# A change to a kernel

A Trainium2 kernel in Tile. Each change is traced through the code before it is run; then its result is given, and at the end why.

## The reference

~~~python
import jax, jax.numpy as jnp
from jax import lax
import numpy as np
D_MODEL = 2048
BATCH = 1
SEQ = 512
DEPTH = 1
CHUNK = 64
D_MIX = D_MODEL
D_A = D_MIX // 2
D_B = D_MIX - D_A
GROUP_DIM = 64
N_GROUPS_A = D_A // GROUP_DIM
N_GROUPS_B = D_B // GROUP_DIM
CONV_A_WIDTH = 3
CONV_B_WIDTH = 31
D_IN = 3 * D_A + 2 * D_B
D_FF = 4 * D_MODEL
EPS = 1e-6
kernel_name = "hybrid_shortconv_conformer_conv_block"
def rms_norm(x, gain):
    xf = x.astype(jnp.float32)
    y = xf * lax.rsqrt(jnp.mean(xf * xf, axis=-1, keepdims=True) + EPS)
    return (y * gain.astype(jnp.float32)).astype(x.dtype)
def layer_norm(x, gain, bias):
    xf = x.astype(jnp.float32)
    mu = jnp.mean(xf, axis=-1, keepdims=True)
    var = jnp.mean(jnp.square(xf - mu), axis=-1, keepdims=True)
    y = (xf - mu) * lax.rsqrt(var + EPS)
    return (y * gain.astype(jnp.float32) + bias.astype(jnp.float32)).astype(x.dtype)
def causal_dwconv(u, w):
    k, c = w.shape
    return lax.conv_general_dilated(
        u, w[:, None, :].astype(u.dtype),
        window_strides=(1,),
        padding=[(k - 1, 0)],
        dimension_numbers=("NWC", "WIO", "NWC"),
        feature_group_count=c,
    )
def setup_inputs(seed: int = 0) -> dict:
    key = jax.random.key(seed)
    ks = jax.random.split(key, 16)
    f32 = jnp.float32
    def normal(k, shape, scale):
        return jax.random.normal(k, shape, f32) * scale
    def gain(k, n):
        return jnp.ones((DEPTH, n), f32) + normal(k, (DEPTH, n), 0.02)
    return {
        "x": normal(ks[0], (BATCH, SEQ, D_MODEL), 1.0),
        "mix_pre_gain": gain(ks[1], D_MODEL),
        "w_in": normal(ks[2], (DEPTH, D_MODEL, D_IN), D_MODEL ** -0.5),
        "conv_a_w": normal(ks[3], (DEPTH, CONV_A_WIDTH, D_A), CONV_A_WIDTH ** -0.5),
        "conv_b_w": normal(ks[4], (DEPTH, CONV_B_WIDTH, D_B), CONV_B_WIDTH ** -0.5),
        "conv_b_bias": normal(ks[5], (DEPTH, D_B), 0.02),
        "ln_b_gain": gain(ks[6], D_B),
        "ln_b_bias": normal(ks[7], (DEPTH, D_B), 0.02),
        "w_out": normal(ks[8], (DEPTH, D_MIX, D_MODEL), D_MIX ** -0.5),
        "mix_post_gain": gain(ks[9], D_MODEL),
        "mlp_pre_gain": gain(ks[10], D_MODEL),
        "w_up": normal(ks[11], (DEPTH, D_MODEL, D_FF), D_MODEL ** -0.5),
        "w_down": normal(ks[12], (DEPTH, D_FF, D_MODEL), D_FF ** -0.5),
        "mlp_post_gain": gain(ks[13], D_MODEL),
    }
def reference(x, mix_pre_gain, w_in, conv_a_w, conv_b_w, conv_b_bias, ln_b_gain,
              ln_b_bias, w_out, mix_post_gain, mlp_pre_gain, w_up, w_down,
              mlp_post_gain):
    h = x
    for l in range(DEPTH):
        u = rms_norm(h, mix_pre_gain[l])
        p = jnp.einsum("bsd,de->bse", u, w_in[l])
        b_gate, c_gate, v_a, val_b, gate_b = jnp.split(
            p, [D_A, 2 * D_A, 3 * D_A, 3 * D_A + D_B], axis=-1)
        y_a = b_gate * causal_dwconv(c_gate * v_a, conv_a_w[l])
        g = val_b * jax.nn.sigmoid(gate_b)
        g = causal_dwconv(g, conv_b_w[l]) + conv_b_bias[l].astype(g.dtype)
        y_b = jax.nn.silu(layer_norm(g, ln_b_gain[l], ln_b_bias[l]))
        mixed = jnp.concatenate([y_a, y_b], axis=-1)
        o = jnp.einsum("bse,ed->bsd", mixed, w_out[l])
        h = h + rms_norm(o, mix_post_gain[l])
        m = rms_norm(h, mlp_pre_gain[l])
        z = jnp.square(jax.nn.relu(jnp.einsum("bsd,df->bsf", m, w_up[l])))
        z = jnp.einsum("bsf,fd->bsd", z, w_down[l])
        h = h + rms_norm(z, mlp_post_gain[l])
    return h
_drawn_inputs = setup_inputs
def setup_inputs(seed=0):
    import zlib
    import numpy as np
    out = dict(_drawn_inputs(seed))
    spreads = {}
    factors = {'conv_b_bias': 3.24,
     'ln_b_gain': 5.826,
     'ln_b_bias': 7.285,
     'mix_post_gain': 3.732,
     'mlp_pre_gain': 13.362,
     'mlp_post_gain': 17.156}
    for name, (base, spread) in spreads.items():
        noise = np.random.default_rng([zlib.crc32(name.encode()), seed]).standard_normal(out[name].shape)
        drawn = base * np.exp(spread * noise) if base else spread * noise
        out[name] = __import__('jax').numpy.asarray(drawn.astype(out[name].dtype))
    for name, factor in factors.items():
        out[name] = (out[name] * factor).astype(out[name].dtype)
    return out
~~~

## The kernel

This version passes the check below.

~~~python
from collections import deque
from contextlib import ExitStack
import concourse.bass as bass
import concourse.tile as tile
from concourse import mybir
from concourse._compat import with_exitstack
F32 = mybir.dt.float32
F32R = mybir.dt.float32r
AF = mybir.ActivationFunctionType
ALU = mybir.AluOpType
P = 128
S = 512
TOK = S // 2
D = 2048
DA = 1024
FF = 8192
EPS = 1e-6
KT = D // P
HALF = KT // 2
WCOLS = HALF * P
TAPS_A = 3
TAPS_B = 31
NB = DA // P
N_UP = FF // P
CHUNK = HALF
N_CHUNK = N_UP // CHUNK
START = 4
UP_PLAIN = 8
MT_B, MT_C, MT_V, MT_VAL, MT_GATE = (i * NB for i in range(5))
_PAR = {}
_at = 0
for _name, _n in (
    ("mix_pre_gain", KT),
    ("conv_a_w", TAPS_A * NB),
    ("conv_b_w", TAPS_B * NB),
    ("conv_b_bias", NB),
    ("ln_b_gain", NB),
    ("ln_b_bias", NB),
    ("mix_post_gain", KT),
    ("mlp_pre_gain", KT),
    ("mlp_post_gain", KT),
):
    _PAR[_name] = _at
    _at += _n
N_PAR = _at
@with_exitstack
def encoder_block(ctx: ExitStack, tc: tile.TileContext, x, par, w_in, w_out, w_up, w_down, out):
    nc = tc.nc
    pool = lambda name, bufs, **kw: ctx.enter_context(tc.tile_pool(name=name, bufs=bufs, **kw))
    const = pool("const", 1)
    stats = pool("stats", 2)
    tmp = pool("tmp", 9)
    raws = pool("raws", 6)
    slots = pool("slots", 42)
    psum = pool("psum", 7, space=bass.MemoryType.PSUM)
    psum_stat = pool("psum_stat", 1, space=bass.MemoryType.PSUM)
    dram = pool("dram", 1, space=bass.MemoryType.DRAM)
    ctx.enter_context(tc.manual_schedule())
    serial = iter(range(1 << 20))
    new = lambda p, shape, dt, tag: p.tile(shape, dt, name=f"{tag}_{next(serial)}", tag=tag)
    scratch = lambda cols=S: new(tmp, [P, cols], F32, "tmp")
    slot = lambda shape, dt=F32: new(slots, shape, dt, "slot")
    bank = lambda cols=S: new(psum, [P, cols], F32, "bank")
    par_sb = const.tile([P, N_PAR], F32, name="par_sb")
    nc.scalar.dma_start(par_sb[:, :KT], par[:, :KT])
    col = lambda name, i: par_sb[:, _PAR[name] + i : _PAR[name] + i + 1]
    ones = const.tile([P, P], F32, name="ones")
    nc.gpsimd.memset(ones, 1.0)
    eps = const.tile([P, 1], F32, name="eps")
    nc.gpsimd.memset(eps, EPS)
    def split(value, hi, lo, gain=None):
        if gain is None:
            nc.scalar.activation(hi, value, AF.Copy)
            nc.vector.tensor_tensor(lo, value, hi.bitcast(F32), op=ALU.subtract)
        else:
            nc.scalar.activation(hi, value, AF.Copy, scale=gain)
            nc.vector.scalar_tensor_tensor(
                out=lo, in0=value, scalar=gain, in1=hi.bitcast(F32), op0=ALU.mult, op1=ALU.subtract
            )
    def split_pair(value, gain=None):
        t = slot([P, 2, S], F32R)
        split(value, t[:, 0, :], t[:, 1, :], gain)
        return t
    class Stationary:
        def __init__(self):
            self.ahead = 1
            self.sources, self.raw, self.jobs, self.high, self.parts = [], [], [], [], []
            self.taken = 0
        def source(self, ap):
            self.sources.append(ap)
            return len(self.sources) - 1
        def load(self, upto):
            while len(self.raw) < min(upto, len(self.sources)):
                t = new(raws, [P, WCOLS], F32, "raw")
                nc.sync.dma_start(t, self.sources[len(self.raw)])
                self.raw.append(t)
        def get(self, n):
            self.load(n + 1)
            return self.raw[n]
        def pieces(self, count):
            assert not self.raw and not self.parts
            for n in range(count):
                self.raw.append(new(raws, [P, WCOLS], F32, "raw"))
                self.high.append(None)
                self.parts.append((slot([P, WCOLS], F32R), slot([P, WCOLS], F32R)))
            raw, parts = list(self.raw), list(self.parts)
            def load(i):
                c = slice(i * 2 * P, (i + 1) * 2 * P)
                for n in range(count):
                    nc.sync.dma_start(raw[n][:, c], self.sources[n][:, c])
            def cut(i):
                c = slice(i * 2 * P, (i + 1) * 2 * P)
                for n in range(count):
                    split(raw[n][:, c], *(t[:, c] for t in parts[n]))
            return load, cut
        def plain(self, ap):
            n = self.source(ap)
            self.jobs.append((lambda: self.get(n), n + 1))
        def strassen(self, l11, l12, l21, l22):
            n11, n21, n22, n12 = (self.source(a) for a in (l11, l21, l22, l12))
            s = {}
            def add(name, a, b, op=ALU.subtract):
                s[name] = slot([P, WCOLS])
                nc.vector.tensor_tensor(s[name], a, b, op=op)
            def p1():
                return self.get(n11)
            def p6():
                add("s1", self.get(n21), self.get(n22), ALU.add)
                add("s2", s["s1"], self.get(n11))
                return s["s2"]
            def p5():
                return s["s1"]
            def p2():
                return self.get(n12)
            def p7():
                add("s3", self.get(n11), self.get(n21))
                return s["s3"]
            def p4():
                add("s4", self.get(n12), s["s2"])
                return self.get(n22)
            def p3():
                return s["s4"]
            first = n11
            self.jobs += [
                (p1, 0), (p6, 0), (p5, 0), (p2, 0), (p7, first + 2), (p4, first + 4), (p3, first + 4)
            ]
        def prepare(self, upto):
            upto = min(upto, len(self.jobs))
            while len(self.parts) < upto:
                while len(self.high) < min(len(self.parts) + 2, len(self.jobs)):
                    value = self.jobs[len(self.high)][0]()
                    hi = slot([P, WCOLS], F32R)
                    nc.scalar.activation(hi, value, AF.Copy)
                    self.high.append((value, hi))
                value, hi = self.high[len(self.parts)]
                lo = slot([P, WCOLS], F32R)
                nc.vector.tensor_tensor(lo, value, hi.bitcast(F32), op=ALU.subtract)
                done = self.jobs[len(self.parts)][1]
                if done:
                    self.load(done + self.ahead)
                self.parts.append((hi, lo))
        def take(self, n, ahead):
            first = self.taken
            self.taken += n
            self.prepare(self.taken + ahead)
            got = self.parts[first : first + n]
            self.parts[first : first + n] = [None] * n
            return got
    W = Stationary()
    halves = lambda w: [w[:, h * WCOLS : (h + 1) * WCOLS] for h in range(2)]
    def plain_tiles(w, order, group=0):
        for h in range(2):
            for m in order[:group]:
                W.plain(halves(w[m])[h])
        for m in order[group:]:
            for h in halves(w[m]):
                W.plain(h)
    in_plan = [("b", j, m + j) for j in range(NB) for m in (MT_GATE, MT_VAL)]
    in_plan += [("a", j, m + j) for j in range(NB) for m in (MT_C, MT_V, MT_B)]
    plain_tiles(w_in, [m for _, _, m in in_plan], START)
    plain_tiles(w_out, list(range(KT)), START)
    plain_tiles(w_up, list(range(UP_PLAIN)), START)
    for m in range(UP_PLAIN, N_UP, 2):
        W.strassen(*halves(w_up[m]), *halves(w_up[m + 1]))
    for c in range(N_CHUNK - 1):
        for m in range(KT):
            W.plain(w_down[c, m])
    for _ in range(2):
        for m in range(KT):
            W.plain(w_down[N_CHUNK - 1, m])
    def products(ps, blocks, first=True, last=True):
        todo = []
        for (shi, slo), (mhi, mlo) in blocks:
            todo += [(shi, mlo), (slo, mhi)]
        todo += [(shi, mhi) for (shi, _), (mhi, _) in blocks]
        for n, (s, m) in enumerate(todo):
            nc.tensor.matmul(ps, s, m, start=first and n == 0, stop=last and n == len(todo) - 1)
    def block(part, b):
        return tuple(w[:, b * P : (b + 1) * P] for w in part)
    def both(pair, cols=slice(0, S)):
        return pair[:, 0, cols], pair[:, 1, cols]
    def full_tile(parts, moving):
        ps = bank()
        products(ps, [(block(parts[k // HALF], k % HALF), both(moving[k])) for k in range(KT)])
        return ps
    def k_major(n, make_moving):
        pss = [bank() for _ in range(n)]
        for k in range(KT):
            h, b = divmod(k, HALF)
            if b == 0:
                parts = W.take(n, 0)
            if HALF // 2 <= b and b - HALF // 2 < n:
                W.prepare(W.taken + b - HALF // 2 + 1)
            mhi, mlo = both(make_moving(k))
            for ps, part in zip(pss, parts):
                hi, lo = block(part, b)
                nc.tensor.matmul(ps, hi, mlo, start=k == 0, stop=False)
                nc.tensor.matmul(ps, lo, mhi, start=False, stop=False)
                nc.tensor.matmul(ps, hi, mhi, start=False, stop=k == KT - 1)
        return pss
    def column_sums(tiles, cols=S):
        ps = new(psum_stat, [P, S], F32, "sums")
        for n, t in enumerate(tiles):
            nc.tensor.matmul(ps[:, :cols], ones, t, start=n == 0, stop=n == len(tiles) - 1)
        return ps[:, :cols]
    def inverse_root(ps, count, cols=S):
        y, v = scratch(cols), scratch(cols)
        nc.scalar.activation(y, ps, AF.Abs_reciprocal_sqrt, scale=1.0 / count, bias=eps)
        nc.vector.tensor_scalar(
            out=v, in0=ps, scalar1=1.0 / count, scalar2=EPS, op0=ALU.mult, op1=ALU.add
        )
        nc.vector.scalar_tensor_tensor(out=v, in0=v, scalar=-0.5, in1=y, op0=ALU.mult, op1=ALU.mult)
        nc.vector.tensor_tensor(v, v, y, op=ALU.mult)
        r = new(stats, [P, cols], F32, "rstd")
        nc.vector.scalar_tensor_tensor(out=r, in0=v, scalar=1.5, in1=y, op0=ALU.add, op1=ALU.mult)
        return r
    class Sum:
        def __init__(self, cols=S):
            self.total, self.cols = None, cols
        def add(self, t):
            if self.total is None:
                self.total = new(stats, [P, self.cols], F32, "sum")
                nc.gpsimd.tensor_copy(self.total, t)
            else:
                nc.gpsimd.tensor_tensor(self.total, self.total, t, op=ALU.add)
        def square(self, t):
            sq = scratch(self.cols)
            nc.scalar.activation(sq, t, AF.Square)
            return sq
        def add_square(self, t):
            self.add(self.square(t))
    chains = [deque() for _ in range(3)]
    norm_steps = deque()
    def pump(n):
        while n > 0:
            ready = [c for c in chains if c]
            for c in ready:
                c.popleft()()
            n -= len(ready)
            if not any(chains[:2]) and norm_steps and norm_steps[0][0]:
                cost, f = norm_steps.popleft()
                f()
                n -= cost
            elif not ready:
                return
    def pump_sums():
        if not any(chains[:2]) and norm_steps and not norm_steps[0][0]:
            norm_steps.popleft()[1]()
    xs = {}
    def load_x(upto):
        for k in range(len(xs), min(upto, KT)):
            xs[k] = scratch()
            nc.sync.dma_start(xs[k], x[:, k * S : (k + 1) * S])
    x_sum = Sum()
    load_pieces, cut_pieces = W.pieces(START)
    def mixer_input(k):
        if k % 2 == 0 and k < HALF:
            cut_pieces(k // 2)
        load_x(k + 6)
        t = split_pair(xs[k], col("mix_pre_gain", k))
        x_sum.add_square(xs[k])
        u.append(t)
        return t
    for i in range(HALF // 2):
        load_x(min(2 * i + 1, 5))
        load_pieces(i)
        load_x(min(2 * i + 2, 5))
    nc.scalar.dma_start(par_sb[:, KT:], par[:, KT:])
    W.load(START + 2)
    u = []
    pss = k_major(START, mixer_input)
    W.ahead = 6
    x_sums = column_sums([x_sum.total])
    half_par = const.tile([P, (TAPS_B + 2) * NB], F32, name="half_par")
    half = {}
    for name, at, n in (
        ("conv_b_w", 0, TAPS_B * NB), ("ln_b_gain", TAPS_B * NB, NB), ("ln_b_bias", (TAPS_B + 1) * NB, NB)
    ):
        nc.vector.tensor_scalar(
            out=half_par[:, at : at + n], in0=par_sb[:, _PAR[name] : _PAR[name] + n],
            scalar1=0.5, scalar2=None, op0=ALU.mult,
        )
        half[name] = at
    half_col = lambda name, i: half_par[:, half[name] + i : half[name] + i + 1]
    conv_b, conv_sum = [], Sum()
    norm = {}
    def glu(j, ps_gate, ps_val):
        g = slot([P, TAPS_B - 1 + S])
        nc.gpsimd.memset(g[:, : TAPS_B - 1], 0.0)
        t, v = scratch(), scratch()
        nc.vector.tensor_tensor(t, ps_gate, norm["x"], op=ALU.mult)
        nc.scalar.activation(t, t, AF.Tanh, scale=0.5)
        nc.vector.tensor_tensor(v, ps_val, norm["x"], op=ALU.mult)
        nc.vector.scalar_tensor_tensor(
            out=g[:, TAPS_B - 1 :], in0=t, scalar=1.0, in1=v, op0=ALU.add, op1=ALU.mult
        )
        if j % 2 == 0:
            norm["conv"] = slot([P, 2, S])
        acc = norm["conv"][:, j % 2, :]
        conv_b.append(acc)
        def tap(k):
            w = half_col("conv_b_w", k * NB + j)
            if k == 0:
                nc.vector.tensor_scalar(
                    out=acc, in0=g[:, :S], scalar1=w, scalar2=col("conv_b_bias", j),
                    op0=ALU.mult, op1=ALU.add,
                )
            else:
                nc.vector.scalar_tensor_tensor(
                    out=acc, in0=g[:, k : k + S], scalar=w, in1=acc, op0=ALU.mult, op1=ALU.add
                )
        chains[j % 2].extend((lambda k=k: tap(k)) for k in range(TAPS_B))
        chains[j % 2].append(lambda: conv_sum.add(acc))
    mixed = [None] * KT
    def short_conv(j, ps_c, ps_v, ps_b):
        r = norm["x"]
        c, v, b, t = (scratch() for _ in range(4))
        cv = slot([P, TAPS_A - 1 + S])
        nc.gpsimd.memset(cv[:, : TAPS_A - 1], 0.0)
        for to, ps in ((c, ps_c), (v, ps_v), (b, ps_b)):
            nc.vector.tensor_tensor(to, ps, r, op=ALU.mult)
        def tap(k):
            w = col("conv_a_w", k * NB + j)
            if k == 0:
                nc.vector.tensor_scalar(
                    out=t, in0=cv[:, :S], scalar1=w, scalar2=None, op0=ALU.mult
                )
            else:
                nc.vector.scalar_tensor_tensor(
                    out=t, in0=cv[:, k : k + S], scalar=w, in1=t, op0=ALU.mult, op1=ALU.add
                )
        def finish():
            mixed[j] = split_pair(b)
        chains[2].append(lambda: nc.vector.tensor_tensor(cv[:, TAPS_A - 1 :], c, v, op=ALU.mult))
        chains[2].extend((lambda k=k: tap(k)) for k in range(TAPS_A))
        chains[2].append(lambda: nc.vector.tensor_tensor(b, b, t, op=ALU.mult))
        chains[2].append(finish)
    ln_sum = Sum()
    def ln_mean():
        norm["mean"] = column_sums([conv_sum.total])
    def ln_center(j):
        t = conv_b[j]
        nc.vector.scalar_tensor_tensor(
            out=t, in0=norm["mean"], scalar=-1.0 / DA, in1=t, op0=ALU.mult, op1=ALU.add
        )
        ln_sum.add_square(t)
    def ln_var():
        norm["var"] = column_sums([ln_sum.total])
    def ln_root():
        norm["ln"] = inverse_root(norm["var"], DA)
    scaled = {}
    def ln_scale(j, stage):
        t = conv_b[j]
        if stage == 0:
            nc.vector.tensor_tensor(t, t, norm["ln"], op=ALU.mult)
            nc.scalar.activation(
                t, t, AF.Identity, scale=half_col("ln_b_gain", j), bias=half_col("ln_b_bias", j)
            )
            scaled[j] = scratch()
            nc.scalar.activation(scaled[j], t, AF.Tanh)
        elif stage == 1:
            nc.vector.scalar_tensor_tensor(
                out=t, in0=scaled[j], scalar=1.0, in1=t, op0=ALU.add, op1=ALU.mult
            )
        else:
            mixed[NB + j] = split_pair(t)
    def layer_norm():
        norm_steps.append((0, ln_mean))
        norm_steps.extend((1, lambda j=j: ln_center(j)) for j in range(NB))
        norm_steps.append((0, ln_var))
        norm_steps.append((5, ln_root))
        for i in range(NB + 2):
            for stage in range(3):
                if 0 <= i - stage < NB:
                    norm_steps.append((1, lambda j=i - stage, stage=stage: ln_scale(j, stage)))
    def x_norm():
        norm["x"] = inverse_root(x_sums, D)
    held = {"a": [], "b": []}
    evacuate = [x_norm] + [
        lambda j=j: glu(j, pss[2 * j], pss[2 * j + 1]) for j in range(START // 2)
    ]
    for kind, j, m in in_plan[START:]:
        parts = W.take(2, 2)
        for f in evacuate:
            f()
        evacuate = []
        pump_sums()
        ps = full_tile(parts, u)
        held[kind].append(ps)
        if len(held[kind]) == (2 if kind == "b" else 3):
            evacuate.append(
                lambda f=glu if kind == "b" else short_conv, j=j, a=held[kind]: f(j, *a)
            )
            held[kind] = []
            if kind == "b" and j == NB - 1:
                evacuate.append(layer_norm)
        pump(10)
    last_short = evacuate
    o, o_sum = [None] * KT, Sum()
    def keep_output(m, ps):
        if m % 2 == 0:
            norm["o"] = slot([P, 2, S])
        o[m] = norm["o"][:, m % 2, :]
        nc.scalar.activation(o[m], ps, AF.Copy)
        sq = o_sum.square(ps)
        if m < KT - 1:
            o_sum.add(sq)
        return sq
    def mixed_input(k):
        if k == 0:
            for f in last_short:
                f()
        while mixed[k] is None:
            pump(1)
        return mixed[k]
    pss = k_major(START, mixed_input)
    evacuate = [lambda m=m, ps=ps: keep_output(m, ps) for m, ps in enumerate(pss)]
    for m in range(START, KT):
        parts = W.take(2, 2)
        for f in evacuate:
            f()
        ps = full_tile(parts, mixed)
        evacuate = [lambda m=m, ps=ps: keep_output(m, ps)]
    last_sq = evacuate[0]()
    xr = []
    for k in range(0, KT, 2):
        t = slot([P, 2, S])
        nc.sync.dma_start(t, x[:, k * S : (k + 2) * S].rearrange("p (a b) -> p a b", a=2))
        xr.append(t)
    rstd_o = inverse_root(column_sums([o_sum.total, last_sq]), D)
    h_dram = dram.tile([P, KT * S], F32, name="h_dram")
    h_sum = Sum()
    lower, upper = slice(0, TOK), slice(TOK, S)
    mlp_in = []
    def mlp_input(k):
        h, t = xr[k // 2][:, k % 2, :], o[k]
        nc.vector.tensor_tensor(t, t, rstd_o, op=ALU.mult)
        nc.vector.scalar_tensor_tensor(
            out=h, in0=t, scalar=col("mix_post_gain", k), in1=h, op0=ALU.mult, op1=ALU.add
        )
        nc.scalar.activation(o[k], h, AF.Copy, scale=col("mlp_pre_gain", k))
        mlp_in.append(split_pair(o[k]))
        nc.scalar.dma_start(h_dram[:, k * S : (k + 1) * S], h)
        h_sum.add_square(h)
        return mlp_in[k]
    z_dram = dram.tile([P, N_UP * S], F32, name="z_dram")
    def relu_squared(m, value, out):
        nc.scalar.activation(out, value, AF.Relu)
        nc.scalar.activation(out, out, AF.Square)
        nc.scalar.dma_start(z_dram[:, m * S : (m + 1) * S], out)
    def h_norm():
        r = inverse_root(column_sums([h_sum.total]), D)
        nc.vector.tensor_tensor(r, r, r, op=ALU.mult)
        norm["h squared"] = r
    add = lambda out, a, b, op=ALU.add: nc.vector.tensor_tensor(out, a, b, op=op)
    t12, t3, t4 = [], [], []
    def right_sums(i):
        even, odd = o[2 * i], o[2 * i + 1]
        if i % 2 == 0:
            t3.append(slot([P, 4, TOK], F32R))
        if i % 4 == 0:
            t4.append(slot([P, 4, TOK]))
        s12, s3 = scratch(), scratch(TOK)
        add(s12[:, lower], even[:, upper], even[:, lower], ALU.subtract)
        add(s12[:, upper], odd[:, upper], s12[:, lower], ALU.subtract)
        add(s3, odd[:, upper], even[:, upper], ALU.subtract)
        add(t4[i // 4][:, i % 4, :], s12[:, upper], odd[:, lower], ALU.subtract)
        t12.append(split_pair(s12))
        split(s3, t3[i // 2][:, i % 2 * 2, :], t3[i // 2][:, i % 2 * 2 + 1, :])
    def last_right_sum(i):
        split(t4[i // 4][:, i % 4, :], *both(mlp_in[2 * i], upper))
    right_factor = {
        "r11": lambda i: both(mlp_in[2 * i], lower),
        "r21": lambda i: both(mlp_in[2 * i + 1], lower),
        "r22": lambda i: both(mlp_in[2 * i + 1], upper),
        "t1": lambda i: both(t12[i], lower),
        "t2": lambda i: both(t12[i], upper),
        "t3": lambda i: (t3[i // 2][:, i % 2 * 2, :], t3[i // 2][:, i % 2 * 2 + 1, :]),
        "t4": lambda i: both(mlp_in[2 * i], upper),
    }
    pending = deque()
    def run_pending():
        while pending:
            pending.popleft()()
    pss = k_major(START, mlp_input)
    late = [h_norm] + [lambda m=m, ps=ps: relu_squared(m, ps, scratch()) for m, ps in enumerate(pss)]
    for m in range(START, UP_PLAIN):
        parts = W.take(2, 2)
        run_pending()
        ps = full_tile(parts, mlp_in)
        pending.extend(late)
        late = []
        pending.append(lambda m=m, ps=ps: relu_squared(m, ps, scratch()))
        n = HALF // (UP_PLAIN - START)
        for i in range((m - START) * n, (m - START + 1) * n):
            right_sums(i)
    late_sums = deque(range(HALF))
    def product(name):
        (part,) = W.take(1, 3)
        run_pending()
        for _ in range(2):
            if late_sums:
                last_right_sum(late_sums.popleft())
        ps = bank(TOK)
        products(ps, [(block(part, i), right_factor[name](i)) for i in range(HALF)])
        return ps
    def evacuate(f, *args):
        pending.append(lambda: f(*args))
    for m in range(UP_PLAIN, N_UP, 2):
        c1, c2 = scratch(), scratch()
        p1, u = scratch(TOK), scratch(TOK)
        evacuate(nc.scalar.activation, p1, product("r11"), AF.Copy)
        evacuate(add, u, p1, product("t2"))
        p5 = product("t1")
        evacuate(add, c1[:, upper], u, p5)
        evacuate(add, c1[:, lower], p1, product("r21"))
        evacuate(add, u, u, product("t3"))
        evacuate(add, c2[:, upper], u, p5)
        evacuate(add, c2[:, lower], u, product("t4"), ALU.subtract)
        evacuate(relu_squared, m + 1, c2, c2)
        evacuate(add, c1[:, upper], c1[:, upper], product("r22"))
        evacuate(relu_squared, m, c1, c1)
    acc = []
    z, z_raw = {}, {}
    def load_z(k):
        z_raw[k] = scratch()
        nc.sync.dma_start(z_raw[k], z_dram[:, k * S : (k + 1) * S])
    def scale_z(k):
        add(z_raw[k], z_raw[k], norm["h squared"], ALU.mult)
    def split_z(k):
        z[k] = split_pair(z_raw.pop(k))
    def accumulate(c, m, ps, cols):
        if c == 0:
            if m % 2 == 0:
                norm["acc"] = slot([P, 2, S])
            acc.append(norm["acc"][:, m % 2, :])
            nc.scalar.activation(acc[m], ps, AF.Copy)
        else:
            add(acc[m][:, cols], acc[m][:, cols], ps)
    def down_tile(c, m, cols=slice(0, S)):
        (part,) = W.take(1, 3)
        run_pending()
        ps = bank(cols.stop - cols.start)
        products(ps, [(block(part, i), both(z[c * CHUNK + i], cols)) for i in range(CHUNK)])
        pending.append(lambda: accumulate(c, m, ps, cols))
    for k in range(2):
        load_z(k)
    for k in range(CHUNK):
        if k + 2 < CHUNK:
            load_z(k + 2)
        scale_z(k)
        split_z(k)
    for c in range(N_CHUNK - 1):
        for m in range(KT):
            down_tile(c, m)
            k = (c + 1) * CHUNK + m // 2
            if m % 2 == 0:
                load_z(k)
                if m > 0:
                    split_z(k - 1)
            else:
                scale_z(k)
        split_z((c + 2) * CHUNK - 1)
    h_back = {}
    def finish(cols, z_sum, last_sq):
        r = inverse_root(column_sums([z_sum.total, last_sq], TOK), D, TOK)
        for m in range(KT):
            def one(m=m):
                t, h = acc[m][:, cols], h_back[m]
                add(t, t, r, ALU.mult)
                nc.vector.scalar_tensor_tensor(
                    out=h[:, cols], in0=t, scalar=col("mlp_post_gain", m), in1=h[:, cols],
                    op0=ALU.mult, op1=ALU.add,
                )
                nc.sync.dma_start(out[:, m * S + cols.start : m * S + cols.stop], h[:, cols])
            yield one
    todo = deque()
    for n, cols in enumerate((lower, upper)):
        z_sum = Sum(TOK)
        for m in range(KT):
            down_tile(N_CHUNK - 1, m, cols)
            if n == 0:
                if m % 2 == 0:
                    pair = slot([P, 2, S])
                    nc.sync.dma_start(
                        pair, h_dram[:, m * S : (m + 2) * S].rearrange("p (a b) -> p a b", a=2)
                    )
                h_back[m] = pair[:, m % 2, :]
            if m < KT - 1:
                pending.append(lambda m=m, s=z_sum, cols=cols: s.add_square(acc[m][:, cols]))
            if todo and m > 0:
                pending.append(todo.popleft())
        run_pending()
        sq = z_sum.square(acc[KT - 1][:, cols])
        steps = finish(cols, z_sum, sq)
        todo.extend(steps)
        if n == 1:
            while todo:
                todo.popleft()()
def _blocks(w, k_order):
    k, m = w.shape
    w = w.reshape(k // P, P, m // P, P)[k_order]
    return w.transpose(2, 1, 0, 3).reshape(m // P, P, len(k_order) * P)
def _channels(v):
    return v.reshape(-1, P).T
def kernel(**inputs):
    import numpy as np
    import concourse.bacc as bacc
    from concourse.bass_utils import run_bass_kernel_spmd
    a = {k: np.asarray(v) for k, v in inputs.items()}
    natural = list(range(KT))
    even_odd = natural[0::2] + natural[1::2]
    w_up, w_down = a["w_up"][0], a["w_down"][0]
    arrays = {
        "x_in": a["x"][0].T.reshape(KT, P, S).transpose(1, 0, 2).reshape(P, KT * S),
        "par_in": np.concatenate([_channels(a[name][0]) for name in _PAR], axis=1),
        "w_in_in": _blocks(a["w_in"][0], natural),
        "w_out_in": _blocks(a["w_out"][0], natural),
        "w_up_in": np.concatenate(
            [
                _blocks(w_up[:, : UP_PLAIN * P], natural),
                _blocks(w_up[:, UP_PLAIN * P :], even_odd),
            ]
        ),
        "w_down_in": np.stack(
            [
                _blocks(w_down, list(range(c * CHUNK, (c + 1) * CHUNK)))
                for c in range(N_CHUNK)
            ]
        ),
    }
    arrays = {k: np.ascontiguousarray(v) for k, v in arrays.items()}
    nc = bacc.Bacc("TRN2", target_bir_lowering=False, num_devices=1, dynamic_dma_scratch_size=1024)
    args = [nc.dram_tensor(k, v.shape, F32, kind="ExternalInput").ap() for k, v in arrays.items()]
    args.append(nc.dram_tensor("h_out", (P, KT * S), F32, kind="ExternalOutput").ap())
    with tile.TileContext(nc) as tc:
        encoder_block(tc, *args)
    r = run_bass_kernel_spmd(nc, [arrays], core_ids=[0])
    got = r.results[0]["h_out"]
    return got.reshape(P, KT, S).transpose(2, 1, 0).reshape(1, S, D)
~~~

## The check

Each version is built for the chip and then run in the instruction-level simulator with its race detector on. The run must end, and the outputs must be finite and agree with the reference within bounds. A version can fail by a data race, a semaphore race, a deadlock, NaN or inf, wrong values, a read of memory that it has not written, or a refusal by the build. The simulator fills memory that was never written with NaN and refuses most reads of bytes that still belong to an earlier tile. Tile gives a tile its slot at its first write; tiles of one tag take their slots in the order in which the code first writes them, while other ready work may be reordered; a deadlock over slots is found when the kernel is built. The race detector takes semaphore waits and drains, with what follows from them, as order. Queue order serves between TensorE's matmuls and transposes, except in the row-tile case below; on another engine it does not order a compute instruction's write after an earlier compute instruction's read, whatever the distance. It also counts as data races, when nothing orders them, two engines on one PSUM bank and 32-partition quadrant, reads included; two matmuls from different row tiles of one tiling mode into one bank and quadrant; and two Pool instructions in which different Q7 cores both read or both write the same 16 partitions, the cores being counted from each operand's start partition. A wait on an engine's compute instruction covers its earlier compute instructions. Most reads of SBUF or PSUM bytes last written under another tensor's name are refused, padding included.

## Change 1, to the kernel above

~~~diff
--- before.py
+++ after.py
@@ -188,13 +188,15 @@
     for _ in range(2):
         for m in range(KT):
             W.plain(w_down[N_CHUNK - 1, m])
-    def products(ps, blocks, first=True, last=True):
+    def products(ps, blocks, at=None, f=None):
         todo = []
         for (shi, slo), (mhi, mlo) in blocks:
             todo += [(shi, mlo), (slo, mhi)]
         todo += [(shi, mhi) for (shi, _), (mhi, _) in blocks]
         for n, (s, m) in enumerate(todo):
-            nc.tensor.matmul(ps, s, m, start=first and n == 0, stop=last and n == len(todo) - 1)
+            if n == at:
+                f()
+            nc.tensor.matmul(ps, s, m, start=n == 0, stop=n == len(todo) - 1)
     def block(part, b):
         return tuple(w[:, b * P : (b + 1) * P] for w in part)
     def both(pair, cols=slice(0, S)):
@@ -203,20 +205,22 @@
         ps = bank()
         products(ps, [(block(parts[k // HALF], k % HALF), both(moving[k])) for k in range(KT)])
         return ps
-    def k_major(n, make_moving):
+    def together(pss, parts, b, moving, first, last, cols=slice(0, S)):
+        mhi, mlo = both(moving, cols)
+        for ps, part in zip(pss, parts):
+            hi, lo = block(part, b)
+            nc.tensor.matmul(ps[:, cols], hi, mlo, start=first, stop=False)
+            nc.tensor.matmul(ps[:, cols], lo, mhi, start=False, stop=False)
+            nc.tensor.matmul(ps[:, cols], hi, mhi, start=False, stop=last)
+    def k_major(n, make_moving, blocks=KT):
         pss = [bank() for _ in range(n)]
-        for k in range(KT):
-            h, b = divmod(k, HALF)
+        for k in range(blocks):
+            b = k % HALF
             if b == 0:
                 parts = W.take(n, 0)
             if HALF // 2 <= b and b - HALF // 2 < n:
                 W.prepare(W.taken + b - HALF // 2 + 1)
-            mhi, mlo = both(make_moving(k))
-            for ps, part in zip(pss, parts):
-                hi, lo = block(part, b)
-                nc.tensor.matmul(ps, hi, mlo, start=k == 0, stop=False)
-                nc.tensor.matmul(ps, lo, mhi, start=False, stop=False)
-                nc.tensor.matmul(ps, hi, mhi, start=False, stop=k == KT - 1)
+            together(pss, parts, b, make_moving(k), k == 0, k == blocks - 1)
         return pss
     def column_sums(tiles, cols=S):
         ps = new(psum_stat, [P, S], F32, "sums")
@@ -243,8 +247,8 @@
                 nc.gpsimd.tensor_copy(self.total, t)
             else:
                 nc.gpsimd.tensor_tensor(self.total, self.total, t, op=ALU.add)
-        def square(self, t):
-            sq = scratch(self.cols)
+        def square(self, t, cols=None):
+            sq = scratch(cols or self.cols)
             nc.scalar.activation(sq, t, AF.Square)
             return sq
         def add_square(self, t):
@@ -433,36 +437,102 @@
         while mixed[k] is None:
             pump(1)
         return mixed[k]
+    lower, upper = slice(0, TOK), slice(TOK, S)
     pss = k_major(START, mixed_input)
     evacuate = [lambda m=m, ps=ps: keep_output(m, ps) for m, ps in enumerate(pss)]
-    for m in range(START, KT):
+    for m in range(START, KT - 2):
         parts = W.take(2, 2)
         for f in evacuate:
             f()
         ps = full_tile(parts, mixed)
         evacuate = [lambda m=m, ps=ps: keep_output(m, ps)]
-    last_sq = evacuate[0]()
-    xr = []
-    for k in range(0, KT, 2):
-        t = slot([P, 2, S])
-        nc.sync.dma_start(t, x[:, k * S : (k + 2) * S].rearrange("p (a b) -> p a b", a=2))
-        xr.append(t)
-    rstd_o = inverse_root(column_sums([o_sum.total, last_sq]), D)
     h_dram = dram.tile([P, KT * S], F32, name="h_dram")
     h_sum = Sum()
-    lower, upper = slice(0, TOK), slice(TOK, S)
-    mlp_in = []
-    def mlp_input(k):
-        h, t = xr[k // 2][:, k % 2, :], o[k]
-        nc.vector.tensor_tensor(t, t, rstd_o, op=ALU.mult)
+    xr, rstd_o, mlp_in = [], {}, {}
+    def load_xr(k):
+        while len(xr) <= min(k // 2, HALF - 1):
+            t, n = slot([P, 2, S]), 2 * len(xr)
+            nc.sync.dma_start(t, x[:, n * S : (n + 2) * S].rearrange("p (a b) -> p a b", a=2))
+            xr.append(t)
+    def half_tile(m, cols, **hook):
+        ps = bank(TOK)
+        n = (m - (KT - 2)) * 2
+        products(
+            ps,
+            [(block(parts[n + k // HALF], k % HALF), both(mixed[k], cols)) for k in range(KT)],
+            **hook,
+        )
+        return ps
+    def half_sums(pss, cols):
+        squares = [o_sum.square(ps, TOK) for ps in pss]
+        rstd_o[cols.start] = column_sums([o_sum.total[:, cols]] + squares, TOK)
+    def half_norm(pss, cols):
+        for m, ps in zip((KT - 2, KT - 1), pss):
+            nc.scalar.activation(o[m][:, cols], ps, AF.Copy)
+        rstd_o[cols.start] = inverse_root(rstd_o[cols.start], D, TOK)
+    def residual(k, cols):
+        h, t = xr[k // 2][:, k % 2, cols], o[k][:, cols]
+        if cols.stop - cols.start == S:
+            for c in (lower, upper):
+                nc.vector.tensor_tensor(t[:, c], t[:, c], rstd_o[c.start], op=ALU.mult)
+        else:
+            nc.vector.tensor_tensor(t, t, rstd_o[cols.start], op=ALU.mult)
         nc.vector.scalar_tensor_tensor(
             out=h, in0=t, scalar=col("mix_post_gain", k), in1=h, op0=ALU.mult, op1=ALU.add
         )
+    def mlp_split(k, cols):
+        if k not in mlp_in:
+            mlp_in[k] = slot([P, 2, S], F32R)
+        h = xr[k // 2][:, k % 2, :]
+        split(h[:, cols], *both(mlp_in[k], cols), col("mlp_pre_gain", k))
+    def keep_h(k):
+        h = xr[k // 2][:, k % 2, :]
+        nc.scalar.dma_start(h_dram[:, k * S : (k + 1) * S], h)
         nc.scalar.activation(o[k], h, AF.Copy, scale=col("mlp_pre_gain", k))
-        mlp_in.append(split_pair(o[k]))
-        nc.scalar.dma_start(h_dram[:, k * S : (k + 1) * S], h)
         h_sum.add_square(h)
-        return mlp_in[k]
+    parts = W.take(4, 0)
+    for f in evacuate:
+        f()
+    norm["o"] = slot([P, 2, S])
+    o[KT - 2], o[KT - 1] = (norm["o"][:, n, :] for n in range(2))
+    load_xr(3)
+    first = [half_tile(m, lower) for m in (KT - 2, KT - 1)]
+    second = [half_tile(KT - 2, upper, at=16, f=lambda: half_sums(first, lower))]
+    half_norm(first, lower)
+    W.prepare(W.taken + START)
+    second.append(half_tile(KT - 1, upper))
+    HEAD = 4
+    parts = W.take(START, 0)
+    pss = [bank() for _ in range(START)]
+    residual(0, lower)
+    for k in range(HEAD):
+        if k + 1 < HEAD:
+            residual(k + 1, lower)
+        mlp_split(k, lower)
+        together(pss, parts, k, mlp_in[k], k == 0, False, lower)
+        if k == 0:
+            half_sums(second, upper)
+    half_norm(second, upper)
+    residual(0, upper)
+    for k in range(HEAD):
+        residual(k + 1, upper if k + 1 < HEAD else slice(0, S))
+        mlp_split(k, upper)
+        together(pss, parts, k, mlp_in[k], False, False, upper)
+        load_xr(k + 5)
+    for k in range(HEAD):
+        keep_h(k)
+    for k in range(HEAD, KT):
+        b = k % HALF
+        if b == 0:
+            parts = W.take(START, 0)
+        if HALF // 2 <= b and b - HALF // 2 < START:
+            W.prepare(W.taken + b - HALF // 2 + 1)
+        load_xr(k + 5)
+        if k + 1 < KT:
+            residual(k + 1, slice(0, S))
+        mlp_split(k, slice(0, S))
+        together(pss, parts, b, mlp_in[k], False, k == KT - 1)
+        keep_h(k)
     z_dram = dram.tile([P, N_UP * S], F32, name="z_dram")
     def relu_squared(m, value, out):
         nc.scalar.activation(out, value, AF.Relu)
@@ -502,7 +572,6 @@
     def run_pending():
         while pending:
             pending.popleft()()
-    pss = k_major(START, mlp_input)
     late = [h_norm] + [lambda m=m, ps=ps: relu_squared(m, ps, scratch()) for m, ps in enumerate(pss)]
     for m in range(START, UP_PLAIN):
         parts = W.take(2, 2)
@@ -563,24 +632,31 @@
         ps = bank(cols.stop - cols.start)
         products(ps, [(block(part, i), both(z[c * CHUNK + i], cols)) for i in range(CHUNK)])
         pending.append(lambda: accumulate(c, m, ps, cols))
-    for k in range(2):
-        load_z(k)
-    for k in range(CHUNK):
-        if k + 2 < CHUNK:
-            load_z(k + 2)
-        scale_z(k)
-        split_z(k)
+    z_steps = deque()
+    def prepare_z(c):
+        for i in range(CHUNK + 4):
+            for f, behind in ((load_z, 0), (scale_z, 2), (split_z, 4)):
+                if 0 <= i - behind < CHUNK:
+                    z_steps.append(lambda f=f, k=c * CHUNK + i - behind: f(k))
+    def z_step(n):
+        while n > 0 and z_steps:
+            z_steps.popleft()()
+            n -= 1
+    def first_z(k):
+        while k not in z:
+            z_step(1)
+        z_step(3)
+        return z[k]
+    prepare_z(0)
+    pending.append(lambda: z_step(8))
+    run_pending()
+    for m, ps in enumerate(k_major(START, first_z, CHUNK)):
+        pending.append(lambda m=m, ps=ps: accumulate(0, m, ps, slice(0, S)))
     for c in range(N_CHUNK - 1):
-        for m in range(KT):
+        prepare_z(c + 1)
+        for m in range(START if c == 0 else 0, KT):
             down_tile(c, m)
-            k = (c + 1) * CHUNK + m // 2
-            if m % 2 == 0:
-                load_z(k)
-                if m > 0:
-                    split_z(k - 1)
-            else:
-                scale_z(k)
-        split_z((c + 2) * CHUNK - 1)
+            z_step(-(-len(z_steps) // (KT - m)))
     h_back = {}
     def finish(cols, z_sum, last_sq):
         r = inverse_root(column_sums([z_sum.total, last_sq], TOK), D, TOK)
~~~

### Trace

1. The hunks, in order.
 - `products` loses `first`/`last` and gains a hook `at`/`f`. It touches bank tiles.
 - `together` is factored out of `k_major`, with `cols`; `k_major` gains `blocks`.
 - `Sum.square` gains `cols` (tmp tag).
 - The end of w_out and the start of w_up are rewritten: tiles 14 and 15 in token halves, per-half norms, `xr` loaded lazily, and `mlp_in` a dict (tags slot, bank, sums, rstd, tmp).
 - The old `k_major(START, mlp_input)` goes.
 - The z preparation becomes a step queue, and chunk 0's first four down tiles run k-major (tmp, slot, bank).

2. `products`: no caller passes `first` or `last`, and `start=n == 0` equals the old default. In `k_major` with `blocks=KT`, `b = k % HALF` and the start/stop flags match the old ones. Closed.

3. Weight order. For w_out, `k_major` takes 8 parts, then m=4..13 take 2 each (20), then `W.take(4, 0)` takes 4: 32 in all. The last four are 14h0, 14h1, 15h0, 15h1. `half_tile` uses `n = (m - 14) * 2` and `parts[n + k // HALF]`, so indices 0..3. `parts` is rebound only after `second.append(half_tile(KT - 1, upper))`. w_up's first 8 parts are h0 of tiles 0..3, then h1 of them. The `W.take(START, 0)` before HEAD and the one at k=8 take these in order. Closed.

4. Statistics. `o_sum` holds squares of tiles 0..13, since `keep_output(13)` runs in `for f in evacuate: f()` after the take. `half_sums` adds the squares of 14 and 15, each [P,256], with `o_sum.total[:, cols]`, also 256 wide. `squares` reads `first`, both complete in program order before the hook at n=16. `rstd_o[0]` and `rstd_o[256]` are separate keys. The single sums bank: the lower sums are read in `half_norm(first, lower)`, and the upper sums are written later, at k==0 of the head. The upper sums are read in `half_norm(second, upper)`, before the next `column_sums`. No overlap.
 The rstd tag has 2 buffers: x, ln, lower, upper. x's last reader is `short_conv` in `mixed_input(0)`, and ln's is `ln_scale`; both come earlier. "h squared" comes after `residual(15)`. Closed.

5. Does the upper half of the w_up banks accumulate on stale data? The first matmul is on `ps[:, lower]` with `start=True` at k=0; the upper half begins with `first=False`. The Trainium skill's PSUM page says that a first matmul clears the written-bits of the whole 2 KiB bank over the quadrants written, and that a matmul without the flag overwrites where the bit is clear. All 128 output partitions are written, and the tile is the full bank. So for upper, k=0, `hi·mlo` finds clear bits and overwrites, then `lo·mhi` adds. Lower k=1..3 carry `start=False` and set only lower columns. No later start falls on these banks before k=15. The intervening `column_sums` starts in its own bank. The suspicion ends in correct sums.

6. PSUM count, 7 banks. Tile 13's bank is evacuated before `first`. `first` (2) and `second` (2) make 4. `half_norm(first, lower)` ends `first`. `pss` (4) plus `second` (2) make 6 until `half_norm(second, upper)`. No cycle: in code order at most 6 of the 7 banks are live at once.

7. Slot count, 42 of 4 KiB. `prepare` leaves one `hi` ahead.
 - After `W.take(4, 0)`: mixed 16, o 7, parts 8, ahead 1 = 32. With the new o pair and two xr: 35.
 - `W.prepare(W.taken + START)` comes after tile 14's last matmul, so its 4 slots can return: 35 - 4 + 8 = 39.
 - Head: mixed has been read for the last time. o 8, parts 9, mlp_in 4, xr 5 = 26.
 - k=7: h0 parts 8, h1 parts 8, ahead 1, o 8, mlp_in 8, xr at most 5 (pairs 0 and 1 ended at `keep_h(3)`) = 38.
 - k=15: h1 parts 8, next parts 8, ahead 1, o 8, mlp_in 16, xr[7] = 42. xr[6] ended with `keep_h(13)`.
 Is 42 one too many? The pool is `slots", 42`, so it just fits, and no other slot tile is live there: conv pairs, g and cv ended before `mixed` was complete. Closed.

8. xr before use. `load_xr(3)` gives pairs 0 and 1. In the upper head loop `load_xr(5)` at k=0 gives pair 2, before `residual(4, ...)` at k=3. At k=9 `load_xr(14)` gives pair 7, well before `residual(14)` at k=13. `while len(xr) <= min(k // 2, HALF - 1)` caps at 8.

9. Residual coverage. Lower is done for 0..3, upper for 0..3 (`residual(0, upper)` then k+1), and 4 in full at k=3. Then 5..15 come at k=4..14. Each h half is updated once. The full-width form multiplies each half of t by its own r before the fused add. `o[14]` and `o[15]` get their lower half in `half_norm(first)` and their upper half in `half_norm(second)`, long before `residual(14)`. `keep_h(k)` overwrites `o[k]` only after that tile's residual. `mlp_split` computes h·gain and its remainder; `o[k]` still receives h·gain for the Strassen sums. `full_tile(parts, mlp_in)` and `last_right_sum` index the dict by integer 0..15, all present. The call `split(h[:, cols], *both(...), col(...))` fills value, hi, lo, gain.
 The sum tag (2): `h_sum.total` is first written in `keep_h(0)`, after `o_sum`'s last read. Closed.

10. z queue for chunk 0: 24 steps. The first 8 are load0, load1, load2, scale0, load3, scale1, load4, scale2. `pending` first runs the last Strassen evacuations, which contain the z_dram stores and set no new scratch. Raw tiles live at once: load(i) to split(i-4), so 5; with c1, c2, p1, u that is 9, and tmp has 9. `first_z(0)` does split0 then load5, scale3, split1. Each later call advances 3: after k=1 step 15 (split2), after k=4 step 24, split7. So z[k] exists for each k=0..7, and the queue is empty. `norm["h squared"]` was set by `h_norm` earlier.

11. Down tiles. `k_major(START, first_z, CHUNK)` takes w_down[0, 0..3], one part each of 8 blocks, start at k=0 and stop at k=7. Its `W.prepare` calls at b=4..7 leave four parts for tiles 4..7, which `take(1, 3)` expects. The four accumulates are pended in order 0..3, so `acc` is appended in index order, and `norm["acc"]` is made at m=0 and 2. Then `down_tile(0, 4)` follows. Banks: 4, then evacuated by `run_pending` before the next bank.
 For c=0, 12 tiles with ceil(24/12)=2 steps finish at m=15. For c≥1, the divisor at m=15 is 1, so the rest is drained. Every z of chunk c+1 is split before its first matmul. Slots: z 16, acc 8, parts 9 = 33.

12. Engines and memory. New PSUM reads are by the scalar engine (`Square`, `Copy`) and, in `inverse_root`, by both scalar and vector as before, with Tile ordering same-bank pairs. GpSimd reads only SBUF. Reads of narrow tiles use only their 256 written columns. DMAs touch SBUF and DRAM only.

13. Weighing: no fault is found. The riskiest access is the upper-half matmul with `start=False` at k=0, closed by `together(pss, parts, k, mlp_in[k], k == 0, False, lower)`, whose start clears the whole bank. Second is the 42-slot peak at k=15, closed by the release of xr[6] at `keep_h(13)`. A builder rule on a group opened over half a bank would be the residual risk, and the printed lines show none. The forecast is a pass.

Verdict before the run: it passes the check (chance of passing: 87 in 100).

### Result

The version passed the check.

## Why change 1 passed

A near version gave wrong values:

~~~text
output 0 (1, 512, 2048): relative error 1.431e+00 (under 2e-2 is asked for); farthest at (0, 480, 2030): -269.9339904785156 for -0.4216127395629883
~~~

From that version to this one:

~~~diff
--- before.py
+++ after.py
@@ -491,9 +491,9 @@
         nc.scalar.activation(o[k], h, AF.Copy, scale=col("mlp_pre_gain", k))
         h_sum.add_square(h)
-    norm["o"] = slot([P, 2, S])
-    o[KT - 2], o[KT - 1] = (norm["o"][:, n, :] for n in range(2))
     parts = W.take(4, 0)
     for f in evacuate:
         f()
+    norm["o"] = slot([P, 2, S])
+    o[KT - 2], o[KT - 1] = (norm["o"][:, n, :] for n in range(2))
     load_xr(3)
     first = [half_tile(m, lower) for m in (KT - 2, KT - 1)]
~~~

The place that could most easily break is the output pair of tiles 12 and 13. `keep_output` looks up `norm["o"]` when it runs, and only an even `m` makes a new pair. After the shortened loop, `evacuate` still holds `keep_output` for m = 13. It is odd, so it takes `norm["o"][:, 1, :]` of whatever pair the name then holds.

Here `for f in evacuate:` runs before `norm["o"] = slot([P, 2, S])`, so tile 13 lands in the pair made at m = 12. The new pair serves only `o[KT - 2]` and `o[KT - 1]`.

The near version rebound the name first. Then `o[13]` and `o[15]` were the same bytes, and `half_norm` copied tile 15 over tile 13 before `residual(13)` read it. `residual(13)`, `keep_h(13)` and `residual(15)` then worked on shared storage. Tile orders such accesses, so there was no race and no unwritten read, only finite wrong values, as the message reports. Channel 2030, the last index of the farthest element, is in tile 15; a wrong h also spreads through the MLP. The message names no tile, so the link rests on the moved lines.

The rule comes from the code: late lookup of a shared dict entry. The upper-half start is sound by the Trainium skill's PSUM page, since the lower half's first matmul clears the whole bank's bits.

On a chip. No chip run of this version is shown, and a pass in the simulator leaves that open.

The trace in hindsight. The forecast was right. Steps 3 to 11 carried it: the part order, the written-bits in step 5, the 42-slot peak in step 7 (8 + 8 + 1 + 8 + 16 + 1) and the 24 queue steps in step 10 recount correctly. The gap is the lookup of `norm["o"]`: step 4 notes that `keep_output(13)` runs in the evacuate loop and step 7 counts "the new o pair", but neither asks which pair tile 13 writes. Step 9 took the storage of tiles 14 and 15 as their own without closing it. The pass settles step 13's residual doubt about a builder rule on a group opened over half a bank, for the build and simulator only.

To carry over. When a change peels the last trips off a loop whose deferred evacuations read a shared name such as `norm["o"]`, list the closures still waiting and check that each runs before the name is bound again.
